# A change to a kernel

A Trainium2 kernel in raw Bass. Each change is traced through the code before it is run; then its result is given, and at the end why.

## The inputs

From the reference program:

~~~python
D_MODEL = 2048
BATCH = 1
SEQ = 256
DEPTH = 1
CHUNK = 64
D_PLE = 256
FOX_HEAD_DIM = 64
FOX_WIDTH = D_MODEL // 2
FOX_HEADS = FOX_WIDTH // FOX_HEAD_DIM
Q_BLOCK = 128
SSD_HEAD_DIM = 64
SSD_WIDTH = D_MODEL // 2
SSD_HEADS = SSD_WIDTH // SSD_HEAD_DIM
SSD_GROUPS = 2
SSD_STATE = 128
SSD_CONV = 4
SSD_CONV_DIM = SSD_WIDTH + 2 * SSD_GROUPS * SSD_STATE
MIX_WIDTH = FOX_WIDTH + SSD_WIDTH
IN_SPLITS = [
    FOX_WIDTH,
    FOX_WIDTH,
    FOX_WIDTH,
    FOX_HEADS,
    SSD_WIDTH,
    SSD_GROUPS * SSD_STATE,
    SSD_GROUPS * SSD_STATE,
    SSD_WIDTH,
    SSD_HEADS,
]
IN_COLS = int(sum(IN_SPLITS))
D_FF = 5632
FFN_CONV = 3
EPS = 1e-6
kernel_name = "hybrid_fox_ssd_convffn_ple"
_drawn_inputs = setup_inputs
def setup_inputs(seed: int = 0) -> dict:
    key = jax.random.key(seed)
    ks = jax.random.split(key, 24)
    f32 = jnp.float32
    def nrm(k, shape, scale):
        return jax.random.normal(k, shape, f32) * scale
    def gain(k, shape):
        return 1.0 + 0.05 * jax.random.normal(k, shape, f32)
    dt0 = jnp.exp(jax.random.uniform(ks[8], (DEPTH, SSD_HEADS), f32,
                                     np.log(1e-3).astype(np.float32), np.log(1e-1).astype(np.float32)))
    dt_bias = dt0 + jnp.log(-jnp.expm1(-dt0))
    return {
        "x": jax.random.normal(ks[0], (BATCH, SEQ, D_MODEL), f32),
        "p": jax.random.normal(ks[1], (DEPTH, BATCH, SEQ, D_PLE), f32),
        "mix_norm_w": gain(ks[2], (DEPTH, D_MODEL)),
        "w_in": nrm(ks[3], (DEPTH, D_MODEL, IN_COLS), D_MODEL ** -0.5),
        "fox_forget_bias": jax.random.uniform(ks[4], (DEPTH, FOX_HEADS), f32, 1.0, 4.0),
        "ssd_conv_w": nrm(ks[5], (DEPTH, SSD_CONV, SSD_CONV_DIM), SSD_CONV ** -0.5),
        "ssd_conv_b": nrm(ks[6], (DEPTH, SSD_CONV_DIM), 0.02),
        "ssd_dt_bias": dt_bias,
        "ssd_A_log": jnp.log(jax.random.uniform(ks[7], (DEPTH, SSD_HEADS), f32, 1.0, 16.0)),
        "ssd_D": gain(ks[9], (DEPTH, SSD_HEADS)),
        "ssd_norm_w": gain(ks[10], (DEPTH, SSD_WIDTH)),
        "w_out": nrm(ks[11], (DEPTH, MIX_WIDTH, D_MODEL), MIX_WIDTH ** -0.5),
        "ffn_norm_w": gain(ks[12], (DEPTH, D_MODEL)),
        "w_gate_up": nrm(ks[13], (DEPTH, D_MODEL, 2 * D_FF), D_MODEL ** -0.5),
        "ffn_conv_w": nrm(ks[14], (DEPTH, FFN_CONV, D_FF), FFN_CONV ** -0.5),
        "ffn_conv_b": nrm(ks[15], (DEPTH, D_FF), 0.02),
        "w_down": nrm(ks[16], (DEPTH, D_FF, D_MODEL), D_FF ** -0.5),
        "ple_norm_w": gain(ks[17], (DEPTH, D_MODEL)),
        "w_ple_gate": nrm(ks[18], (DEPTH, D_MODEL, D_MODEL), D_MODEL ** -0.5),
        "w_ple_proj": nrm(ks[19], (DEPTH, D_PLE, D_MODEL), D_PLE ** -0.5),
        "final_norm_w": gain(ks[20], (D_MODEL,)),
    }
def setup_inputs(seed=0):
    import zlib
    import numpy as np
    out = dict(_drawn_inputs(seed))
    spreads = {}
    factors = {'ssd_conv_b': 3.428, 'ffn_conv_b': 6.964, 'ple_norm_w': 8.0}
    for name, (base, spread) in spreads.items():
        noise = np.random.default_rng([zlib.crc32(name.encode()), seed]).standard_normal(out[name].shape)
        drawn = base * np.exp(spread * noise) if base else spread * noise
        out[name] = __import__('jax').numpy.asarray(drawn.astype(out[name].dtype))
    for name, factor in factors.items():
        out[name] = (out[name] * factor).astype(out[name].dtype)
    return out
~~~

## The kernel

This version passes the check below. Parts that the changes do not touch are left out, as marked.

~~~python
from contextlib import ExitStack
import concourse.bass as bass
from concourse import mybir
F32 = mybir.dt.float32
F32R = mybir.dt.float32r
BF16 = mybir.dt.bfloat16
ALU = mybir.AluOpType
ACT = mybir.ActivationFunctionType
AX_X = mybir.AxisListType.X
P = 128
EPS = 1e-6
MASKED = -1e30
RING = 4
CHUNK = 1024
COLS = 512
# ... lines 16 to 20 left out
def build(nc, x, p, mix_norm_w, w_in, fox_forget_bias, ssd_conv_w, ssd_conv_b, ssd_dt_bias, ssd_A_log,
          ssd_D, ssd_norm_w, w_out, ffn_norm_w, w_gate_up, ffn_conv_w, ffn_conv_b, w_down, ple_norm_w,
          w_ple_gate, w_ple_proj, final_norm_w, out):
    _, T, D = x.shape
    TT = T // P
# ... lines 26 to 29 left out
    HD = W // H
# ... lines 31 to 37 left out
    KC = ssd_conv_w.shape[1]
# ... lines 39 to 41 left out
    KU = KD // 2
# ... lines 43 to 50 left out
    class Group:
        def __init__(self, name, view, col, operand, banks, chunks, by_token=False, cols=COLS):
            self.name, self.view, self.col, self.operand = name, view, col, operand
            self.banks, self.chunks, self.by_token, self.cols = banks, chunks, by_token, cols
            self.wide = cols < COLS
    SET_A, SET_B, SET_C, SET_D = (2, 3), (4, 5), (0, 1), (6, 7)
    KP = KD // 2
# ... lines 58 to 60 left out
    for n, c in in_cols:
        banks = lambda: (SET_A, SET_B)[len(in_groups) % 2]
        if n == "q0" or n[0] == "v":
            in_groups.append(Group(n, win_v, c, "h", banks(), KP, n[0] == "v"))
        else:
            for i in range(2):
                in_groups.append(Group(n + "ab"[i], win_v, c + i * HALF, "h", banks(), KP // 2, cols=HALF))
    wide_names = [g.name for g in in_groups if g.wide]
    assert in_groups[-1].banks == SET_A
    OUT_SETS, DOWN_SETS = (SET_B, SET_A, SET_C, SET_D), (SET_C, SET_A, SET_B, SET_D)
    out_groups = [Group(f"o{i}", wout_v, COLS * i, "mix", b, KP, by_token=True) for i, b in enumerate(OUT_SETS)]
    halves = [(g, 0, KP // 2) for g in range(3)] + [(g, KP // 2, KP) for g in range(3)] + [(3, 0, KP)]
    front = [(g, c) for g in in_groups for c in range(g.chunks)]
    front += [(out_groups[g], c) for g, a, b in halves for c in range(a, b)]
    n_ffn = len(front)
    n_down = n_ffn + NU * KU
    KDN = FT // 2
# ... lines 78 to 83 stand in the diff
        pg = Group(f"pg{i}", wpg_v, COLS * i, "h", GATE_BANKS[i % 2], KP, by_token=True)
        tail += [(pg, c) for c in range(KP)]
        tail.insert(-(KP - PROJ_AT), (Group(f"pp{i}", wpp_v, COLS * i, "p", PROJ_BANKS, 1, by_token=True), 0))
    n_last = n_ple + (NDN - 1) * (KP + 1)
    assert n_ffn % RING == 0 and n_down % RING == 0 and n_ple % RING == 0 and NU % 2 == 0 and KU % RING == 0 and KDN % RING == 2
    X_PIECES = [(0, 1), (1, 2)] + [(a, a + 2) for a in range(2, KD // 2, 2)]
    def last_of(steps, base):
        return {g.name: base + i for i, (g, c) in enumerate(steps)}
    done = last_of(front, 0) | last_of(tail, n_ple)
    ctx = ExitStack()
    with ctx:
        def sb(name, shape, dt=F32):
            return ctx.enter_context(nc.sbuf_tensor(name, shape, dt))
        def sem(name):
            return ctx.enter_context(nc.semaphore(name))
        xtok = sb("xtok", [P, TT, D])
# ... lines 100 to 109 left out
        rms_col = sb("rms_col", [P, TT])
# ... lines 111 to 115 left out
        eps = sb("eps", [P, 1])
        arena = (nc.sbuf_base + 63) // 64 * 64
        top = [0]
        def at(name, shape, dt=F32, offset=None):
            size = 4 if dt != BF16 else 2
            for n in shape[1:]:
                size *= n
            offset = top[0] if offset is None else offset
            top[0] = max(top[0], (offset + size + 31) // 32 * 32)
            assert arena + top[0] <= nc.sbuf_usable_end, (name, arena + top[0], nc.sbuf_usable_end)
            return nc.alloc_sbuf_tensor_at(name, shape, dt, offset=arena + offset)
        K1 = 1024
# ... lines 128 to 166 left out
        for place in (40 * K1, 8 * FT * T):
            turn_blocks.append(at(f"turn_blocks{len(turn_blocks)}", [P, TT, COLS], offset=place))
            turned_cols.append(at(f"turned_cols{len(turned_cols)}", [P, TT * NB, MT, BLK], offset=place + 4 * K1))
        turn_dram = nc.dram_tensor("turn_dram", [TT, P, COLS], F32)
        x_squares = at("x_squares", [P, D], offset=0)
        ptok = at("ptok", [P, TT, DP], offset=56 * K1)
        par_rows = at("par_rows", [P, 3, P], offset=58 * K1)
        mix_rows = at("mix_rows", [KD, P], offset=60 * K1)
        scan_keep, cum = at("scan_keep", [2 * H, T], offset=64 * K1), at("cum", [2 * H, T], offset=65 * K1)
        fd_raw = at("fd_raw", [4 * H, T], offset=66 * K1)
        fdt = at("fdt", [P, 6, TT, 2 * H], offset=70 * K1)
        bias_tok, a_tok = (at(n, [P, 2 * H], offset=70 * K1 + (12 + i) * 8 * H) for i, n in enumerate(("bias_tok", "a_tok")))
        idle_in = at("idle_in", [P, COLS], BF16, offset=72 * K1)
        mixHi, mixLo = at("mixHi", [P, KD, T], F32R, 0), at("mixLo", [P, KD, T], F32R, 16 * K1)
# ... lines 181 to 184 left out
        gate_out = at("gate_out", [P, 2, T])
        silu_g = at("silu_g", [P, 2, T])
        unit_spare = at("unit_spare", [P, COLS])
        flat = lambda t: t[:, :, :].rearrange("p a t -> p (a t)")
        unit_tok, unit_blocks = (flat(sumsq), flat(sq)), (flat(rms), unit_spare[:, :])
        unit_dram = nc.dram_tensor("unit_dram", [TT, P, COLS], F32)
        gate_x = at("gate_x", [P, TT, COLS], offset=16 * K1)
# ... lines 192 to 202 stand in the diff
        o = 2 * KD
        par_ssdn, o = par[:, 0, o:o + WT], o + WT
        par_cb, o = par[:, 0, o:o + CT], o + CT
        par_fb = par[:, 0, o:o + FT]
        par_spans = (o + FT, KC * CT + FT, 2 * FT)
        assert max(par_spans) <= P
        par_cw = [par[:, 1, i * CT:(i + 1) * CT] for i in range(KC)]
        par_fw = [par[:, 1, KC * CT:KC * CT + FT], par[:, 2, 0:FT], par[:, 2, FT:2 * FT]]
        w_landed = [sem(f"w_landed{s}") for s in range(RING)]
        w_hi_made, w_lo_made, w_used = sem("w_hi_made"), sem("w_lo_made"), sem("w_used")
        first_landed, first_hi_made, first_lo_made = map(sem, ("first_landed", "first_hi_made", "first_lo_made"))
        gain_landed, gain_turned, gain_copied = sem("gain_landed"), sem("gain_turned"), sem("gain_copied")
        par_landed, p_landed = sem("par_landed"), sem("p_landed")
        tables_loaded, idle_in_made = sem("tables_loaded"), sem("idle_in_made")
        x_landed = [sem(f"x_landed{j}") for j in range(len(X_PIECES))]
        fd_landed, small_landed, alog_landed = sem("fd_landed"), sem("small_landed"), sem("alog_landed")
        pool_step, consts_made, masks_made = sem("pool_step"), sem("consts_made"), sem("masks_made")
        par_turned, par_copied, p_turned, p_hi_made, p_lo_made = map(
            sem, ("par_turned", "par_copied", "p_turned", "p_hi_made", "p_lo_made"))
        x_turned, x_new = sem("x_turned"), sem("x_new")
        blocks_made, blocks_out, cols_landed = sem("blocks_made"), sem("blocks_out"), sem("cols_landed")
        h_hi_made, h_lo_made = sem("h_hi_made"), sem("h_lo_made")
        x_squared, x_summed, root_made, rms_col_made, rms_spread, rms_made = map(
            sem, ("x_squared", "x_summed", "root_made", "rms_col_made", "rms_spread", "rms_made"))
        dve_evac = sem("dve_evac")
        part_made, part_added, qk_scaled, qk_landed, conv_first = map(
            sem, ("part_made", "part_added", "qk_scaled", "qk_landed", "conv_first"))
        conv_step, silu_made = sem("conv_step"), sem("silu_made")
        xs_turned, xdt_made, xdt_hi_made, xdt_lo_made = map(sem, ("xs_turned", "xdt_made", "xdt_hi_made", "xdt_lo_made"))
        cb_ready, cb_copied = sem("cb_ready"), sem("cb_copied")
        wfd_hi_made, wfd_lo_made, fd_ready, fd_step, fd_abs, fd_exp, a_exp = map(
            sem, ("wfd_hi_made", "wfd_lo_made", "fd_ready", "fd_step", "fd_abs", "fd_exp", "a_exp"))
        fd_copied, fd_turned, falls_made, falls_turned, cum_made, cum_turned = map(
            sem, ("fd_copied", "fd_turned", "falls_made", "falls_turned", "cum_made", "cum_turned"))
        fox_rows_made, dt_copied = sem("fox_rows_made"), sem("dt_copied")
        d_paired = sem("d_paired")
        ssd_rows_made, ssd_rows_out, falls_bounded = sem("ssd_rows_made"), sem("ssd_rows_out"), sem("falls_bounded")
        q_filled, fox_rows_out, fox_rows_landed = sem("q_filled"), sem("fox_rows_out"), sem("fox_rows_landed")
        spread_landed = [sem(f"spread_landed{s}") for s in range(ROWS_AHEAD)]
        v_hi_made, v_lo_made = sem("v_hi_made"), sem("v_lo_made")
        s_ready, max_made, prob_made, inv_made, prob_normed, prob_turned, prob_hi_made, prob_lo_made = map(
            sem, ("s_ready", "max_made", "prob_made", "inv_made", "prob_normed", "prob_turned", "prob_hi_made", "prob_lo_made"))
        o_ready, y_part_made, y_made = map(sem, ("o_ready", "y_part_made", "y_made"))
        decay_made, m_made, m_hi_made, m_lo_made, yo_ready, yo_part_made, y_summed, ys_made = map(
            sem, ("decay_made", "m_made", "m_hi_made", "m_lo_made", "yo_ready", "yo_part_made", "y_summed", "ys_made"))
        z_scaled, z_made, gated, y_squared, y_sums_made, y_root_made, y_rms_made, y_normed = map(
            sem, ("z_scaled", "z_made", "gated", "y_squared", "y_sums_made", "y_root_made", "y_rms_made", "y_normed"))
        mix_hi_made, mix_lo_made = sem("mix_hi_made"), sem("mix_lo_made")
        ffn_step, ffn_silu, ffn_act, ffn_hi, gate_out_free = map(
            sem, ("ffn_step", "ffn_silu", "ffn_act", "ffn_hi", "gate_out_free"))
        unit_left, unit_turned, unit_out, unit_landed = map(
            sem, ("unit_left", "unit_turned", "unit_out", "unit_landed"))
        gain_fin_landed, stored = sem("gain_fin_landed"), sem("stored")
# ... lines 256 to 261 stand in the diff
            if n >= RING:
                sp.wait_ge(w_lo_made, n + RING * q - RING + 1)
            sp.dma_start(w_raw[:, n % RING, :].rearrange("p (a c) -> p a c", a=src.shape[1]), src).then_inc(w_landed[n % RING], 16)
        def load_unit_chunk(sp, n, src, q=0):
            if n >= RING:
                sp.wait_ge(w_lo_made, n + RING * q - RING + 1)
            for a in range(2):
# ... lines 269 to 274 left out
        def parts(n):
            if n_last <= n < n_last + KP - 1:
                return last_hi[:, n - n_last, :], last_lo[:, n - n_last, :]
            return w_hi[:, n % RING, :], w_lo[:, n % RING, :]
        def make_hi(act, n, q=0):
            act.wait_ge(*landed(n, q))
            if RING <= n < n_last:
                act.wait_ge(w_used, n + RING * q - RING + 1)
            elif n >= n_last + KP - 1:
                act.wait_ge(w_used, n_last)
            act.activation(parts(n)[0], w_raw[:, n % RING, :], ACT.Copy).then_inc(w_hi_made, 1)
        def make_lo(dve, n, q=0):
            dve.wait_ge(w_hi_made, n + RING * q + 1)
            hi, lo = parts(n)
            dve.tensor_tensor(lo, w_raw[:, n % RING, :], hi, ALU.subtract).then_inc(w_lo_made, 1)
# ... lines 290 to 292 left out
        def multiply_by_pass(pe, n, tiles, bank_of, hi_made, lo_made, turn=None):
            def one_pass(parts_, part):
                for i, k, m, start, stop in tiles:
                    dst = ps[:, bank_of[m // 2], (m % 2) * T:(m % 2) * T + T]
                    mm = pe.matmul(dst, parts_[:, n % RING, i * P:(i + 1) * P], h_parts[:, k, part, :],
# ... lines 298 to 310 left out
        def multiply_wide(pe, n, both_of, bank_of, first, last, q=0):
            pe.wait_ge(w_lo_made, n + RING * q + 1)
            tiles = CHUNK // P
            for i in range(tiles):
                k, m = divmod(i, len(bank_of))
                both = both_of(k)
                hi, lo = (w[:, n % RING, i * P:(i + 1) * P] for w in (w_hi, w_lo))
                pe.matmul(ps[:, bank_of[m], T:2 * T], lo, both[:, 0, :],
                          start=first and k == 0, stop=False, skip_group_check=True)
                mm = pe.matmul(ps[:, bank_of[m], :], hi, both.rearrange("p b t -> p (b t)"),
                               start=False, stop=last and k == tiles // len(bank_of) - 1, skip_group_check=True)
            return mm.then_inc(w_used, 1)
        def pair_tiles(first, last):
            return [(kk, m, first and kk == 0, last and kk == 1) for kk in range(2) for m in range(MT)]
        UNIT_BANKS = (SET_C, SET_A)
# ... lines 326 to 350 left out
        def carry_back(sp, norm, i):
            n = carried_before(norm, i)
            sp.wait_ge(blocks_out, 16 * (n + 1))
            if i > 0:
                sp.wait_ge(h_lo_made, norm * KD + MT * i)
            by_quarter = turn_dram.rearrange("t (i k) (j c) -> j k (t i) c", k=BLK, j=NB)
            for j in range(NB):
# ... lines 358 to 364 stand in the diff
                return multiply_wide(pe, n, lambda k: h_parts[:, 4 * c + k, :, :], g.banks, first, last)
            pe.wait_ge(w_lo_made, n + 1)
            order = [(kk, t) for t in range(TT) for kk in range(2)] if last else [(kk, t) for kk in range(2) for t in range(TT)]
# ... lines 368 to 383 stand in the diff
        evacuated |= {f"o{i}": (x_new, TT * (i + 1)) for i in range(NDN)}
        evacuated |= {f"dn{i}": (x_new, TT * (NDN + i + 1)) for i in range(NDN)}
        part_freed = {n: (conv_step, CONV_STEPS * i + 1) for i, n in enumerate(n for n in wide_names if n[0] in "bx")}
        qk_names = [n for n in wide_names if n[0] in "qk"]
        part_freed |= {n: (qk_landed, 32 * (i + 1)) for i, n in enumerate(qk_names)}
        part_freed |= {n: (z_scaled, i + 1) for i, n in enumerate(n for n in wide_names if n[0] == "z")}
        def part_of(g):
# ... lines 391 to 395 left out
        def wait_banks(pe, name, banks):
            waits = {}
            for b in banks:
# ... lines 399 to 401 left out
                bank_user[b] = evacuated[name]
# ... lines 403 to 413 left out
        def plan():
# ... lines 415 to 454 left out
            a0 = end["v0"]
# ... lines 456 to 484 left out
        GROUP = KP + 1
# ... lines 486 to 494 left out
        TURN_BANK, SPARE_BANK = 6, 7
        X_BANKS = (0, 1, 6, 7)
        XS_BANKS = (0, 1, 6, 7)
# ... lines 498 to 500 left out
        def _(sp):
            as_rows = lambda a: a.rearrange("(r p) -> r p", p=P)
            x_v = x[0].rearrange("(t p) n -> p t n", p=P)
            for j, (a, b) in enumerate(X_PIECES):
                cols = slice(2 * a * P, 2 * b * P)
# ... lines 506 to 556 left out
            for g in range(NDN):
                n0 = n_down + g * KDN
                cols = slice(g * COLS, (g + 1) * COLS)
                peeled = 14
                for c in range(peeled):
# ... lines 562 to 567 left out
                    elif c == CARRY_OUT:
                        carry_out(sp, 2, g - 1)
                    elif c == CARRY_BACK:
                        carry_back(sp, 2, g - 1)
                    load_chunk(sp, n0 + c, wdn_v[:, 2 * c:2 * c + 2, cols])
                with sp.Fori(0, (KDN - peeled) // RING) as q:
                    for j in range(RING):
                        load_chunk(sp, n0 + peeled + j, wdn_v[:, bass.ds(q * (2 * RING) + 2 * (peeled + j), 2), cols], q)
            for i, (g, c) in enumerate(tail):
                if i == LAST_OUT:
                    carry_out(sp, 2, NDN - 1)
                if i == LAST_BACK:
                    carry_back(sp, 2, NDN - 1)
                load_chunk(sp, n_ple + i, chunk_of(g, c))
# ... lines 582 to 593 stand in the diff
            steps = [0]
            def link(ins):
                steps[0] += 1
                ins.then_inc(pool_step, 1)
            def linked():
                pool.wait_ge(pool_step, steps[0])
            def select(dst, src, keep, fill, base, per_partition, per_column, n):
                return pool.affine_select(out=dst, in_=src, compare_op=keep, fill=fill, base=base,
# ... lines 602 to 608 left out
            pool.memset(eps[:, :], EPS).then_inc(consts_made, 1)
# ... lines 610 to 678 left out
        def _(pe):
# ... lines 680 to 687 left out
            def turn_x(b):
# ... lines 689 to 693 left out
                for kk in range(2):
                    for t in range(TT):
                        k = 2 * b + kk
                        mm = pe.transpose(ps[:, X_BANKS[b % len(X_BANKS)], kk * T + t * P:kk * T + t * P + P],
# ... lines 698 to 715 left out
            def turn_par():
                pe.wait_ge(par_landed, 16 * 12)
                pe.wait_ge(h_lo_made, KD)
                for i, r in enumerate(par_spans):
                    mm = pe.transpose(ps[:, 1, i * P:i * P + r], par_rows[0:r, i, :], ident[0:r, 0:r])
                mm.then_inc(par_turned, 1)
            def turn_p():
                pe.wait_ge(p_landed, 16)
                pe.wait_ge(h_lo_made, KD)
                for kk in range(2):
                    for t in range(TT):
                        mm = pe.transpose(ps[:, 0, kk * T + t * P:kk * T + t * P + P],
                                          ptok[:, t, kk * P:(kk + 1) * P], ident[:, :])
                mm.then_inc(p_turned, 1)
            def spread_rms(norm, bank):
                pe.wait_ge(rms_col_made, norm + 1)
                for t in range(TT):
                    mm = pe.matmul(ps[:, bank, t * P:(t + 1) * P], rms_col[:, t:t + 1].to_broadcast([P, P]), ident[:, :],
# ... lines 734 to 775 left out
            def fox(i):
                if 2 <= i < H + 2:
# ... lines 778 to 781 left out
                    for b in range(3):
                        mm = pe.transpose(ps[:, TURN_BANK, b * P:(b + 1) * P], prob[:, h % 2, b * P:(b + 1) * P], ident[:, :])
                    mm.then_inc(prob_turned, 1)
                if i >= 3:
# ... lines 786 to 791 left out
                    for n, (probs, width, t) in enumerate(VALUE_ORDER):
                        a, b, dst = ((0, T, 0), (T, 3 * P, P))[t]
                        mm = pe.matmul(ps[0:width, s_bank(h + 1), dst:T], v_parts[:, t, h, 0:width], probs[:, h % 2, a:b],
# ... lines 795 to 814 left out
            def ssd(i):
                if i >= 2:
# ... lines 817 to 822 left out
                    for n, (m, width, t) in enumerate(STATE_ORDER):
                        a, b, dst = ((0, T, 0), (T, 3 * P, P))[t]
                        mm = pe.matmul(ps[0:width, s_bank(h), dst:T], xdt_parts[:, t, h, 0:width], m[:, h % 2, a:b],
                                       start=n == 0, stop=n in (1, 3), skip_group_check=True)
                    mm.then_inc(yo_ready, 1)
            def turn_xs(half):
# ... lines 829 to 835 left out
                for t in range(TT):
                    for j in range(WT // 2):
                        mm = pe.transpose(ps[:, XS_BANKS[TT * half + t], j * P:(j + 1) * P],
# ... lines 839 to 863 left out
            def ffn_chunk(n, k, half, q=0):
                pe.wait_ge(w_lo_made, n + RING * q + 1)
                first, last = k == 0, k == KU - 1
                order = [(kk, t) for t in range(TT) for kk in range(2)] if last else [(kk, t) for kk in range(2) for t in range(TT)]
                for kk, t in order:
                    hi, lo = (w[:, n % RING, kk * COLS:(kk + 1) * COLS] for w in (w_hi, w_lo))
                    dst = ps[:, UNIT_BANKS[half][t], :]
# ... lines 871 to 873 left out
                    mm = pe.matmul(dst, b, hi, start=False, stop=last and kk == 1)
                mm.then_inc(w_used, 1)
            for j in range(2):
                for k in range(KU):
                    if j == 0:
                        if k == 0:
                            pe.wait_ge(*evacuated["o2"])
                        pe.wait_ge(h_lo_made, KD + 2 * k + 2)
                    elif k == 0:
                        pe.wait_ge(*evacuated["o1"])
# ... lines 884 to 890 left out
            for g in range(NDN):
                n0 = n_down + g * KDN
                def chunk(j):
                    n = n0 + j
                    first, last = j == 0, j == KDN - 1
                    pe.wait_ge(w_lo_made, n + 1)
                    order = [(kk, t) for t in range(TT) for kk in range(2)] if last else [(kk, t) for kk in range(2) for t in range(TT)]
                    for kk, t in order:
                        a, b = (o_[:, 2 * j + kk, t * P:(t + 1) * P] for o_ in (actHi, actLo))
                        hi, lo = (w[:, n % RING, kk * COLS:(kk + 1) * COLS] for w in (w_hi, w_lo))
                        dst = ps[:, DOWN_SETS[g][t], :]
                        pe.matmul(dst, a, hi, start=first and kk == 0, stop=False)
                        pe.matmul(dst, a, lo, start=False, stop=False)
                        mm = pe.matmul(dst, b, hi, start=False, stop=last and kk == 1)
                    return mm.then_inc(w_used, 1)
# ... lines 906 to 912 left out
            for n, (g, c) in enumerate(tail):
                i = n // GROUP
                if g.name[:2] == "pg" and c == 0:
                    if i < 2:
                        pe.wait_ge(*evacuated[f"dn{i}"])
                    else:
                        pe.wait_ge(ple_sig, TT * (i - 1))
                if g.name[:2] == "pp":
                    if i == 0:
                        pe.wait_ge(*evacuated["dn2"])
                    else:
                        pe.wait_ge(ple_mul, TT * i)
# ... lines 925 to 933 stand in the diff
                return act.activation(dst, src, ACT.Copy, scale=scale)
            def make_h(norm, k, gain):
                if norm > 0:
                    source, landings = carried_x(norm, k)
                    act.wait_ge(cols_landed, landings)
                    copy(by_block(hHi[:, k, :]), source, gain[:, k:k + 1]).then_inc(h_hi_made, 1)
                    return
                source, turn = turned_x(k)
                act.wait_ge(x_turned, turn)
                copy(hHi[:, k, :], source, gain[:, k:k + 1]).then_inc(h_hi_made, 1)
            def square_columns(norm, i):
                for t in range(TT):
# ... lines 946 to 948 left out
                    act.activation(sq[:, :, :], xtok[:, t, i * COLS:(i + 1) * COLS], ACT.Square,
                                   accum_out=x_ssq[:, norm - 1, t, i:i + 1]).then_inc(x_squared, 1)
            def root_x(norm):
                if norm == 0:
                    act.wait_ge(x_squared, TT)
                    act.wait_ge(tables_loaded, 1)
                else:
                    act.wait_ge(x_summed, norm)
                act.activation(root[:, T:T + TT], x_sum[:, norm, :], ACT.Sqrt, bias=eps[:, :], scale=1.0 / D).then_inc(root_made, 1)
            def conv_silu(u):
                act.wait_ge(conv_step, CONV_STEPS * (u + 1))
                dst = bcT[:, 2 * u:2 * u + 2, :] if u < 2 else xsT[:, 2 * (u - 2):2 * (u - 2) + 2, :]
                act.activation(dst, conv_out[:, u % 2, :, :], ACT.Silu).then_inc(silu_made, 1)
            def leave_v(g):
                act.wait_ge(w_used, done[g.name] + 1)
                half = int(g.name[1])
                heads = slice(half * H // 2, (half + 1) * H // 2)
                for t in range(TT):
                    act.activation(v_parts[:, t, heads, 0:HD], ps[:, g.banks[t], :].rearrange("p (h d) -> p h d", d=HD),
                                   ACT.Copy, scale=rms_col[:, t:t + 1]).then_inc(v_hi_made, 1)
# ... lines 969 to 972 left out
            def take_part(g):
                i = wide_names.index(g.name)
                act.wait_ge(w_used, done[g.name] + 1)
# ... lines 976 to 978 left out
            def conv_first_tap(u):
# ... lines 980 to 982 left out
                for e in range(2):
                    ch = conv_channel(u) + e
                    act.activation(conv_out[:, u % 2, e, :], conv_in[:, e, 4:4 + T], ACT.Identity, bias=par_cb[:, ch:ch + 1],
                                   scale=par_cw[KC - 1][:, ch:ch + 1]).then_inc(conv_first, 1)
# ... lines 987 to 1010 left out
            def fox(i):
# ... lines 1012 to 1023 left out
                if i < H:
# ... lines 1025 to 1028 left out
                    for t, (a, b) in enumerate(((0, P), (P, 3 * P))):
                        act.activation(prob[:, h % 2, a:b], prob[:, h % 2, a:b], ACT.Exp, scale=-1.0,
                                       bias=neg_max[:, h, t:t + 1], accum_out=row_sum[:, h, t:t + 1]).then_inc(prob_made, 1)
            def ssd(i):
# ... lines 1033 to 1044 left out
                if i < H:
# ... lines 1046 to 1052 left out
                    for t, (a, b) in enumerate(((0, T), (T, 3 * P))):
                        act.activation(row[:, a:b], row[:, a:b], ACT.Relu, bias=cum_tok[:, t, H + h:H + h + 1],
                                       scale=-1.0).then_inc(falls_bounded, 1)
# ... lines 1056 to 1110 left out
            def ffn_unit_hi(u):
                act.wait_ge(ffn_act, u + 1)
                dst = actHi[:, 2 * u:2 * u + 2, :] if isinstance(u, int) else actHi[:, bass.ds(u * 2, 2), :]
# ... lines 1114 to 1157 left out
            def ple_sigmoid(i, only=(0, 1)):
                for t in only:
                    if t == 0:
                        act.wait_ge(gate_first, i + 1)
                        act.wait_ge(rms_col_made, 3)
                    else:
                        act.wait_ge(w_used, n_ple + GROUP * (i + 1) if i < NDN - 1 else n_last + 1)
                    if i > 0:
                        act.wait_ge(ple_mul, TT * (i - 1) + t + 1)
                    act.activation(pg_sig[:, t, :], ps[:, GATE_BANKS[i % 2][t], :], ACT.Sigmoid,
                                   scale=rms_col[:, t:t + 1]).then_inc(ple_sig, 1)
            def square(i, t):
                act.wait_ge(out_added, TT * i + t + 1)
                if i + t > 0:
                    act.wait_ge(out_squared, TT * i + t)
                act.activation(squares[:, :], xtok[:, t, i * COLS:(i + 1) * COLS], ACT.Square,
                               accum_out=out_ssq[:, t, i:i + 1]).then_inc(out_squared, 1)
            for n in range(len(tail)):
                make_hi(act, n_ple + n)
                if n == LEAD:
                    leave_down(NDN - 1)
                if n == LEAD + 1:
                    root_x(2)
                if n == LAST_H:
                    turn_down(NDN - 1)
                for i in range(NDN - 1):
                    if n == i * GROUP + SIG_AT:
                        ple_sigmoid(i)
# ... lines 1186 to 1205 stand in the diff
                dve.wait_ge(h_hi_made, norm * KD + k // 2 * 2 + 2)
                if norm > 0:
                    dve.scalar_tensor_tensor(by_block(hLo[:, k, :]), carried_x(norm, k)[0], gain[:, k:k + 1], by_block(hHi[:, k, :]),
                                             ALU.mult, ALU.subtract).then_inc(h_lo_made, 1)
                    return
                dve.scalar_tensor_tensor(hLo[:, k, :], turned_x(k)[0], gain[:, k:k + 1], hHi[:, k, :],
                                         ALU.mult, ALU.subtract).then_inc(h_lo_made, 1)
            def add_columns(i, banks):
                for t in range(TT):
                    cols = xtok[:, t, i * COLS:(i + 1) * COLS]
                    dve.tensor_tensor(cols, ps[:, banks[t], :], cols, ALU.add).then_inc(x_new, 1)
            def turn_blocks_of(norm, i):
# ... lines 1218 to 1220 left out
                for t in range(TT):
                    dve.wait_ge(x_new, NDN * TT * (norm - 1) + TT * i + t + 1)
                    dve.transpose(turn_blocks[norm - 1][:, t, :].rearrange("p (j m q) -> p m j q", j=NB, q=BLK),
                                  xtok[:, t, i * COLS:(i + 1) * COLS].rearrange("p (m j k) -> p m j k", j=NB, k=BLK)
                                  ).then_inc(blocks_made, 1)
            def sum_columns(norm):
                dve.wait_ge(x_squared, TT + NDN * TT * norm)
                dve.reduce_sum(x_sum[:, norm, :], x_ssq[:, norm - 1, :, :], AX_X).then_inc(x_summed, 1)
            def invert_root(norm):
                dve.wait_ge(root_made, norm + 1)
                dve.reciprocal(rms_col[:, :], root[:, T:T + TT]).then_inc(rms_col_made, 1)
            def copy_rms(norm, bank):
                dve.wait_ge(rms_spread, norm + 1)
                for j in range(2):
                    ins = dve.tensor_copy(rms[:, j, :], ps[:, bank, 0:T])
                ins.then_inc(rms_made, 1)
                dve.wait_ge(rms_made, norm + 1)
            pair = lambda bank: ps[:, bank, :].rearrange("p (a t) -> p a t", a=2)
            def conv_taps(u, a, b):
                dve.wait_ge(conv_first, 2 * u + 2)
                for back in range(a, b):
                    for e in range(2):
                        dst, src = conv_out[:, u % 2, e, :], conv_in[:, e, 4 - back:4 - back + T]
# ... lines 1244 to 1246 left out
                        dve.scalar_tensor_tensor(dst, src, par_cw[KC - 1 - back][:, ch:ch + 1], dst,
                                                 ALU.mult, ALU.add).then_inc(conv_step, 1)
            def leave_q0():
                dve.wait_ge(w_used, done["q0"] + 1)
                for b in range(2):
                    for e, q in enumerate((qE, qO)):
                        r, k = slice(e * HD, (e + 1) * HD), q_place[e](2 * b)
                        ins = dve.scalar_tensor_tensor(q[r, k:k + 2, :], pair(groups["q0"].banks[b])[r], HD ** -0.5,
                                                       rms[r, :, :], ALU.mult, ALU.mult)
                ins.then_inc(dve_evac, 1)
            def take_part(g):
# ... lines 1258 to 1272 left out
                if g.name[0] == "q":
                    ins = dve.scalar_tensor_tensor(part[:, :, :], part[:, :, :], HD ** -0.5, rms[:, :, :], ALU.mult, ALU.mult)
                elif g.name[0] == "k":
                    ins = dve.tensor_tensor(part[:, :, :], part[:, :, :], rms[:, :, :], ALU.mult)
                else:
                    ins = dve.tensor_tensor(zT[:, k:k + 2, :], part[:, :, :], rms[:, :, :], ALU.mult)
# ... lines 1279 to 1324 left out
            def make_row(attention):
                c = cum[:, :]
                if not attention:
                    by_pair = d_all[:, :].rearrange("p (k e) -> p k e", e=2)
                    for e in range(2):
                        half = slice(e * HD, (e + 1) * HD)
                        ins = dve.tensor_copy(d_pairs[half, :], by_pair[half, :, e])
# ... lines 1332 to 1580 left out
            def gate_projection(i, t):
                dve.wait_ge(ple_sig, TT * i + t + 1)
                if i > 0:
                    dve.wait_ge(out_added, TT * (i - 1) + t + 1)
                dve.tensor_tensor(gate_x[:, t, :], ps[:, PROJ_BANKS[t], :], pg_sig[:, t, :], ALU.mult).then_inc(ple_mul, 1)
            def ple_add(i, t):
                dve.wait_ge(ple_mul, TT * i + t + 1)
                cols = xtok[:, t, i * COLS:(i + 1) * COLS]
                dve.tensor_tensor(cols, cols, gate_x[:, t, :], ALU.add).then_inc(out_added, 1)
            def ple_gain(i, t):
                dve.wait_ge(out_squared, TT * i + t + 1)
                if i + t == 0:
                    dve.wait_ge(gain_fin_landed, 16)
                cols = xtok[:, t, i * COLS:(i + 1) * COLS]
                dve.tensor_tensor(cols, cols, gain_fin[:, i * COLS:(i + 1) * COLS], ALU.mult).then_inc(out_gained, 1)
            for n in range(len(tail)):
                make_lo(dve, n_ple + n)
                if n == LEAD:
                    leave_down(NDN - 1)
                if n == LEAD + 1:
                    sum_columns(2)
                    invert_root(2)
                if n == LAST_H:
                    turn_down(NDN - 1)
                for i in range(NDN - 1):
                    for place, step in ((MUL_AT, gate_projection), (ADD_AT, ple_add), (GAIN_AT, ple_gain)):
# ... lines 1607 to 1629 stand in the diff
def kernel(**inputs):
    import numpy as np
    import concourse.bacc as bacc
    from concourse.bass_utils import run_bass_kernel_spmd
    nc = bacc.Bacc("TRN2", target_bir_lowering=False, num_devices=1)
    arrays, args = {}, []
# ... lines 1636 to 1643 left out
~~~

## The check

Each version is built for the chip and then run in the instruction-level simulator with its race detector on. The run must end, and the outputs must be finite and agree with the reference within bounds. A version can fail by a data race, a semaphore race, a deadlock, NaN or inf, wrong values, a read of memory that it has not written, or a refusal by the build. The simulator fills memory that was never written with NaN and refuses most reads of bytes that still belong to an earlier tile.

## Change 1, to the kernel above

~~~diff
--- before.py
+++ after.py
@@ -78,6 +78,7 @@
     NDN = D // COLS
     n_ple = n_down + NDN * KDN
     PROJ_AT = 6
+    LAST_PIECES = ((0, 0, COLS), (1, 0, COLS // 2), (1, COLS // 2, COLS))
     GATE_BANKS, PROJ_BANKS = (SET_C, SET_A), SET_B
     tail = []
     for i in range(NDN):
@@ -192,11 +193,11 @@
         pg_sig = at("pg_sig", [P, TT, COLS], offset=20 * K1)
         gain_fin = at("gain_fin", [P, D], offset=24 * K1)
         squares = at("squares", [P, COLS], offset=32 * K1)
-        out_ssq = at("out_ssq", [P, TT, NDN], offset=34 * K1)
+        out_ssq = at("out_ssq", [P, TT, NDN + 1], offset=34 * K1)
         last_hi, last_lo = (at(n, [P, KP - 1, CHUNK], F32R, offset=36 * K1 + 4 * CHUNK * (KP - 1) * i)
                             for i, n in enumerate(("last_hi", "last_lo")))
-        out_sum, out_root, out_rms = (at(n, [P, TT], offset=34 * K1 + 128 * (i + 1))
-                                      for i, n in enumerate(("out_sum", "out_root", "out_rms")))
+        out_sum, out_root, out_rms, out_bias = (at(n, [P, TT], offset=34 * K1 + 128 * i)
+                                                for i, n in ((1, "out_sum"), (2, "out_root"), (3, "out_rms"), (5, "out_bias")))
         unread = at("unread", [P, 1], offset=34 * K1 + 512)
         ps = ctx.enter_context(nc.psum_tensor("ps", [P, 8, 512], F32))
         par_ffn, par_ple = (par[:, 0, i * KD:(i + 1) * KD] for i in range(2))
@@ -256,6 +257,7 @@
         gate_first, ple_sig, ple_mul, out_added, out_squared, out_gained = map(
             sem, ("gate_first", "ple_sig", "ple_mul", "out_added", "out_squared", "out_gained"))
         out_sum_made, out_root_made, out_rms_made = map(sem, ("out_sum_made", "out_root_made", "out_rms_made"))
+        half_gated, out_bias_made = sem("half_gated"), sem("out_bias_made")
         out_final, out_final_act = sem("out_final"), sem("out_final_act")
         block = ctx.enter_context(nc.Block())
         def load_chunk(sp, n, src, q=0):
@@ -358,7 +360,7 @@
                 rows_ = slice(j * BLK, (j + 1) * BLK)
                 sp.dma_start(turned_cols[norm - 1][rows_, :, :, :].rearrange("p a m q -> p a (m q)"),
                              by_quarter[j]).then_inc(cols_landed, 16)
-        def multiply_group(pe, n, g, c, only=(0, 1)):
+        def multiply_group(pe, n, g, c, only=(0, 1), a0=0, a1=COLS):
             opHi, opLo = {"h": (hHi, hLo), "mix": (mixHi, mixLo), "p": (pHi, pLo)}[g.operand]
             first, last = c == 0, c == g.chunks - 1
             if g.wide:
@@ -368,16 +370,18 @@
             for i, (kk, t) in enumerate(order):
                 if t not in only:
                     continue
-                hi, lo = (w[:, kk * COLS:(kk + 1) * COLS] for w in parts(n))
-                dst = ps[:, g.banks[t], :]
+                hi, lo = (w[:, kk * COLS + a0:kk * COLS + a1] for w in parts(n))
+                dst = ps[:, g.banks[t], a0:a1]
                 a, b = (o_[:, 2 * c + kk, t * P:(t + 1) * P] for o_ in (opHi, opLo))
                 pe.matmul(dst, a, hi, start=first and kk == 0, stop=False)
                 pe.matmul(dst, a, lo, start=False, stop=False)
                 mm = pe.matmul(dst, b, hi, start=False, stop=last and kk == 1)
                 if g.name[:2] == "pg" and last and i == 1:
                     mm.then_inc(gate_first, 1)
-            if n < n_last or (last and only == (1,)):
+            if n < n_last or (last and only == (1,) and a1 == COLS):
                 mm.then_inc(w_used, 1)
+            elif last and only == (1,):
+                mm.then_inc(half_gated, 1)
         evacuated = {"q0": (dve_evac, 1)} | {n: (part_added, i + 1) for i, n in enumerate(wide_names)}
         evacuated |= {f"v{i}": (v_lo_made, TT * (i + 1)) for i in range(2)}
         NORM = KD // 2
@@ -582,12 +586,17 @@
                 if i == RING:
                     sp.dma_start(gain_fin[:, :], final_norm_w.rearrange("(a n) -> a n", a=1).to_broadcast([P, D])).then_inc(gain_fin_landed, 16)
             out_v = out[0].rearrange("(t p) n -> p t n", p=P)
-            for t in range(TT):
-                for i in range(NDN // 2):
-                    for finished, j in ((out_final, NDN // 2 + i), (out_final_act, i)):
-                        sp.wait_ge(finished, t * (NDN // 2) + i + 1)
-                        cols = slice(j * COLS, (j + 1) * COLS)
-                        sp.dma_start(out_v[:, t, cols], xtok[:, t, cols]).then_inc(stored, 16)
+            def store(finished, count, t, a, b):
+                sp.wait_ge(finished, count)
+                sp.dma_start(out_v[:, t, a:b], xtok[:, t, a:b]).then_inc(stored, 16)
+            last = (NDN - 1) * COLS
+            store(out_final, 1, 0, D // 2, last)
+            store(out_final_act, 1, 0, 0, COLS)
+            store(out_final, 2, 0, last, D)
+            store(out_final_act, 2, 0, COLS, D // 2)
+            store(out_final_act, 3, 1, 0, COLS)
+            store(out_final, 3, 1, D // 2, last + COLS // 2)
+            store(out_final, 4, 1, last + COLS // 2, D)
             sp.wait_ge(stored, 16 * TT * NDN)
         @block.gpsimd
         def _(pool):
@@ -925,9 +934,10 @@
                 if g.name == "pg0":
                     pe.wait_ge(h_lo_made, 2 * KD + 2 * c + 2)
                 multiply_group(pe, n_ple + n, g, c, (0, 1) if i < NDN - 1 or g.name[:2] == "pp" else (0,))
-            for n, (g, c) in enumerate(tail):
-                if n >= len(tail) - GROUP and g.name[:2] == "pg":
-                    multiply_group(pe, n_ple + n, g, c, (1,))
+            for t, a, b in LAST_PIECES[1:]:
+                for n, (g, c) in enumerate(tail):
+                    if n >= len(tail) - GROUP and g.name[:2] == "pg":
+                        multiply_group(pe, n_ple + n, g, c, (t,), a, b)
         @block.scalar
         def _(act):
             def copy(dst, src, scale=1.0):
@@ -1186,20 +1196,49 @@
                     if n == i * GROUP + SQUARE_AT:
                         for t in range(TT):
                             square(i, t)
-            for t in range(TT):
-                ple_sigmoid(NDN - 1, (t,))
+            def last_sigmoid(j):
+                t, a, b = LAST_PIECES[j]
+                act.wait_ge(*((gate_first, NDN), (half_gated, 1), (w_used, n_last + 1))[j])
+                act.wait_ge(ple_mul, TT * (NDN - 2) + t + 1)
+                act.activation(pg_sig[:, t, a:b], ps[:, GATE_BANKS[(NDN - 1) % 2][t], a:b], ACT.Sigmoid,
+                               scale=rms_col[:, t:t + 1]).then_inc(ple_sig, 1)
+            def last_square(j):
+                t, a, b = LAST_PIECES[j]
+                act.wait_ge(out_added, TT * (NDN - 1) + j + 1)
+                act.wait_ge(out_squared, TT * (NDN - 1) + j)
+                act.activation(squares[:, a:b], xtok[:, t, D - COLS + a:D - COLS + b], ACT.Square,
+                               accum_out=out_ssq[:, t, NDN - 1:NDN]).then_inc(out_squared, 1)
+            def load_root(t):
                 act.activation(out_root[:, t:t + 1], eps[:, :], ACT.Sqrt).then_inc(tables_loaded, 1)
-                square(NDN - 1, t)
-                act.wait_ge(out_sum_made, t + 1)
-                act.wait_ge(tables_loaded, 2 + 2 * t)
-                act.activation(out_root[:, t:t + 1], out_sum[:, t:t + 1], ACT.Sqrt, bias=eps[:, :], scale=1.0 / D).then_inc(out_root_made, 1)
-                act.wait_ge(out_gained, TT * (NDN - 1))
-                act.wait_ge(out_rms_made, t + 1)
-                for i in range(NDN // 2):
-                    piece = xtok[:, t, i * COLS:(i + 1) * COLS]
-                    copy(piece, piece, out_rms[:, t:t + 1]).then_inc(out_final_act, 1)
-                if t == 0:
-                    act.activation(unread[:, :], eps[:, :], ACT.Sigmoid).then_inc(tables_loaded, 1)
+            def scale_piece(t, i):
+                piece = xtok[:, t, i * COLS:(i + 1) * COLS]
+                copy(piece, piece, out_rms[:, t:t + 1]).then_inc(out_final_act, 1)
+            last_sigmoid(0)
+            load_root(0)
+            last_square(0)
+            act.wait_ge(out_sum_made, 1)
+            act.wait_ge(tables_loaded, 2)
+            act.activation(out_root[:, 0:1], out_sum[:, 0:1], ACT.Sqrt, bias=eps[:, :], scale=1.0 / D).then_inc(out_root_made, 1)
+            act.wait_ge(out_gained, TT * (NDN - 1))
+            act.wait_ge(out_rms_made, 1)
+            for i in range(NDN // 2):
+                scale_piece(0, i)
+            act.activation(unread[:, :], eps[:, :], ACT.Sigmoid).then_inc(tables_loaded, 1)
+            last_sigmoid(1)
+            last_square(1)
+            last_sigmoid(2)
+            load_root(1)
+            act.wait_ge(out_bias_made, 1)
+            act.wait_ge(tables_loaded, 4)
+            act.wait_ge(out_squared, TT * (NDN - 1) + 3)
+            act.activation(out_root[:, 1:2], out_ssq[:, 1, NDN:NDN + 1], ACT.Sqrt, bias=out_bias[:, 1:2],
+                           scale=1.0 / D).then_inc(out_root_made, 1)
+            act.wait_ge(out_rms_made, 2)
+            for i in range(NDN // 2):
+                scale_piece(1, i)
+            act.wait_ge(out_final_act, 4)
+            act.dma_start(out[0].rearrange("(t p) n -> p t n", p=P)[:, 1, COLS:D // 2],
+                          xtok[:, 1, COLS:D // 2]).then_inc(stored, 16)
         @block.vector
         def _(dve):
             def make_h(norm, k, gain):
@@ -1607,23 +1646,50 @@
                         if n == i * GROUP + place:
                             for t in range(TT):
                                 step(i, t)
-            for t in range(TT):
-                gate_projection(NDN - 1, t)
-                ple_add(NDN - 1, t)
-                dve.wait_ge(out_gained, TT * (NDN - 1))
-                dve.wait_ge(out_squared, TT * (NDN - 1) + t + 1)
-                dve.reduce_sum(out_sum[:, t:t + 1], out_ssq[:, t, :], AX_X).then_inc(out_sum_made, 1)
+            last = D - COLS
+            def last_added(j):
+                t, a, b = LAST_PIECES[j]
+                dve.wait_ge(ple_sig, TT * (NDN - 1) + j + 1)
+                dve.wait_ge(out_added, TT * (NDN - 2) + t + 1)
+                dve.tensor_tensor(gate_x[:, t, a:b], ps[:, PROJ_BANKS[t], a:b], pg_sig[:, t, a:b], ALU.mult).then_inc(ple_mul, 1)
+                dve.wait_ge(ple_mul, TT * (NDN - 1) + j + 1)
+                cols = xtok[:, t, last + a:last + b]
+                dve.tensor_tensor(cols, cols, gate_x[:, t, a:b], ALU.add).then_inc(out_added, 1)
+            def invert_out(t):
                 dve.wait_ge(out_root_made, t + 1)
                 dve.reciprocal(out_rms[:, t:t + 1], out_root[:, t:t + 1]).then_inc(out_rms_made, 1)
                 dve.wait_ge(out_rms_made, t + 1)
-                for i in range(NDN // 2, NDN):
-                    piece = xtok[:, t, i * COLS:(i + 1) * COLS]
-                    if i < NDN - 1:
-                        ins = dve.tensor_scalar(piece, piece, out_rms[:, t:t + 1], None, ALU.mult)
-                    else:
-                        ins = dve.scalar_tensor_tensor(piece, piece, out_rms[:, t:t + 1], gain_fin[:, i * COLS:D],
-                                                       ALU.mult, ALU.mult)
-                    ins.then_inc(out_final, 1)
+            def finish(t, a, b, gain):
+                piece = xtok[:, t, a:b]
+                if not gain:
+                    ins = dve.tensor_scalar(piece, piece, out_rms[:, t:t + 1], None, ALU.mult)
+                else:
+                    ins = dve.scalar_tensor_tensor(piece, piece, out_rms[:, t:t + 1], gain_fin[:, a:b], ALU.mult, ALU.mult)
+                ins.then_inc(out_final, 1)
+            last_added(0)
+            dve.wait_ge(out_gained, TT * (NDN - 1))
+            dve.wait_ge(out_squared, TT * (NDN - 1) + 1)
+            dve.reduce_sum(out_sum[:, 0:1], out_ssq[:, 0, 0:NDN], AX_X).then_inc(out_sum_made, 1)
+            invert_out(0)
+            finish(0, D // 2, last, False)
+            finish(0, last, D, True)
+            t, a, b = LAST_PIECES[1]
+            last_added(1)
+            dve.wait_ge(out_squared, TT * (NDN - 1) + 2)
+            dve.tensor_tensor(xtok[:, t, last + a:last + b], xtok[:, t, last + a:last + b], gain_fin[:, last + a:last + b],
+                              ALU.mult).then_inc(out_gained, 1)
+            dve.reduce_sum(out_sum[:, 1:2], out_ssq[:, 1, 0:NDN], AX_X).then_inc(out_sum_made, 1)
+            dve.wait_ge(out_sum_made, 2)
+            dve.tensor_scalar(out_bias[:, 1:2], out_sum[:, 1:2], 1.0 / D, EPS, ALU.mult, ALU.add).then_inc(out_bias_made, 1)
+            t, a, b = LAST_PIECES[2]
+            last_added(2)
+            dve.wait_ge(out_added, TT * (NDN - 1) + 3)
+            dve.tensor_tensor_reduce(gate_x[:, t, a:b], xtok[:, t, last + a:last + b], xtok[:, t, last + a:last + b], 1.0, 0.0,
+                                     ALU.mult, ALU.add, accum_out=out_ssq[:, t, NDN:NDN + 1]).then_inc(out_squared, 1)
+            invert_out(1)
+            dve.wait_ge(out_gained, TT * (NDN - 1) + 1)
+            finish(1, D // 2, last + a, False)
+            finish(1, last + a, D, True)
 _INS = ["x", "p", "mix_norm_w", "w_in", "fox_forget_bias", "ssd_conv_w", "ssd_conv_b", "ssd_dt_bias", "ssd_A_log",
         "ssd_D", "ssd_norm_w", "w_out", "ffn_norm_w", "w_gate_up", "ffn_conv_w", "ffn_conv_b", "w_down",
         "ple_norm_w", "w_ple_gate", "w_ple_proj", "final_norm_w"]
~~~

### Trace

1. The diff, hunk by hunk (D = 2048, TT = 2, NDN = 4, KP = 8, GROUP = 9, `n_last = n_ple + 27`).
- `LAST_PIECES`: (t 0, 0:512), (t 1, 0:256), (t 1, 256:512).
- `out_ssq` grows to [P, 2, 5]; new `out_bias` at 34K + 640.
- New semaphores `half_gated`, `out_bias_made`.
- `multiply_group` takes a column range `a0:a1` of `ps[:, g.banks[t]]` and of the weights; increments `half_gated` or `w_used`.
- SP: seven stores with new counts on `out_final`, `out_final_act`.
- PE: the t = 1 pass of pg3 runs twice, once per half of the columns.
- ScalarE: `last_sigmoid`, `last_square`, `load_root`, a Sqrt with `out_bias`, and one store of its own.
- VectorE: `last_added`, `invert_out`, `finish`, an early gain, `out_bias`, a `tensor_tensor_reduce` into `out_ssq[:, 1, 4:5]`.

2. SBUF placement. `out_ssq` is 2·5·4 = 40 bytes from 34K, below `out_sum` at 34K + 128. `out_root` +256, `out_rms` +384, `unread` +512 (4 bytes), `out_bias` +640 to +648, below `last_hi` at 36K. No overlap among them.

3. Which banks does PE use for pg3? i = 3, `GATE_BANKS[1] = SET_A = (2, 3)`. The main tail loop runs pg3 with `only=(0,)` into bank 2, and pp3 into `PROJ_BANKS` (4, 5). The new loop then runs:
- piece 1: c = 0..7, `dst = ps[:, 3, 0:256]`, 2 kk × 3 matmuls per chunk, 48 matmuls. At c = 7, `last and only == (1,)` holds with a1 = 256, so `half_gated` becomes 1.
- piece 2: c = 0..7, `dst = ps[:, 3, 256:512]`, 48 matmuls; the last one increments `w_used`, to `n_last + 1`.
Both pieces write bank 3, all 128 partitions.

4. Does the second `start=True` spoil the first half? At piece 2, c = 0, kk = 0 the flag is `first and kk == 0`. The Trainium skill, "PSUM — Partial Sum Buffer", states that such a matmul clears the written-bits of the whole bank but leaves the data. Piece 1's group ended at c = 7 and no later matmul addresses columns 0:256, so those sums stay intact. The values are right.

5. What orders ScalarE's read of bank 3 against PE's piece 2? `last_sigmoid(1)` waits `(half_gated, 1)` and `(ple_mul, TT*(NDN-2) + t + 1 = 6)`, then reads `ps[:, 3, 0:256]`. On PE, the first matmul of piece 2 follows the `half_gated` matmul with one wait only: `pe.wait_ge(w_lo_made, n + 1)`. For c = 0 that count was already met during the t = 0 pass, as were those of all eight chunks. The new loop holds no wait on `ple_sig`. So after `half_gated` fires, PE writes `ps[:, 3, 256:512]` for 48 matmuls while ScalarE is free to read `ps[:, 3, 0:256]`.

6. Could some other wait push the read behind piece 2? ScalarE's earlier waits include `gate_first` 4, `out_added` 7, `out_sum_made` 1, `out_gained` 6, `out_rms_made` 1. All of them trace back to the t = 0 pass through `gate_first`, not to `w_used ≥ n_last + 1`. `make_hi` for the last chunk waits on `w_used` only up to `n_last`. The old code's `act.wait_ge(w_used, ... n_last + 1)` for t = 1 now guards j = 2 alone. Neither direction is ordered. The same PSUM page states that a TensorE write and a ScalarE read on one bank and quadrant collide even at disjoint columns, and that PSUM is to be guarded by bank, not by address. The pair is an unordered bank conflict on every schedule, whether or not the two overlap in time.

7. The other PSUM readers. `last_sigmoid(0)` reads bank 2 after `gate_first` 4, incremented at order index 1 = (kk 1, t 0) of c = 7, the last write to bank 2; PE is then in bank 3. `last_sigmoid(2)` waits for `w_used ≥ n_last + 1`, the last matmul. VectorE's `last_added` reads banks 4 and 5; pp3 precedes pg3's last chunk, and matmuls complete in program order per the Trainium skill, "TensorE: Matmul & The Clock Gate", so `ple_sig` 7 covers it. No other engine touches 4 or 5 then.

8. Semaphore counts. After the loop `ple_sig`, `ple_mul`, `out_added`, `out_squared`, `out_gained` each stand at 6.
- `ple_sig` 7, 8, 9 from j = 0, 1, 2; VectorE waits 6 + j + 1.
- `ple_mul`, `out_added` 7, 8, 9 likewise.
- `out_squared` 7, 8 from ScalarE, 9 from VectorE. Could 9 land before 8? VectorE waits `out_squared ≥ 8` before the early gain, ahead of the reduce, so the order is fixed.
- `tables_loaded`: 2 after `load_root(0)`, 3 after `unread`, 4 after `load_root(1)`, matching the waits 2 and 4.
- `out_final`: 1 (t0 1024:1536), 2 (t0 1536:2048), 3 (t1 1024:1792), 4 (t1 1792:2048); the stores match those ranges.
- `out_final_act` 1..4: t0 0:512, t0 512:1024, t1 0:512, t1 512:1024, the last stored by ScalarE after `wait_ge(out_final_act, 4)`.
- `stored`: 7 + 1 DMAs = 128 = `16 * TT * NDN`, the full total.

9. Deadlock? ScalarE waits `out_bias_made` 1 and `out_squared` 9 after issuing sigmoids 1, 2 and square 1, which are all that VectorE needs to get there. `invert_out(1)` waits `out_root_made` 2, produced next by ScalarE. The chain has no cycle.

10. New reads and their writers. `reduce_sum` now reads `out_ssq[:, t, 0:4]`; column 3 is written by `last_square(0)` and `last_square(1)`, guarded by `out_squared` 7 and 8. `out_ssq[:, 1, 4]` is written by the reduce before the Sqrt (wait 9); `out_ssq[:, 0, 4]` and `out_bias[:, 0]` are never read. `out_bias[:, 1:2]` follows `out_sum_made` 2. The Sqrt gives ssq4/D + sum/D + EPS, the full mean square. Gain: t1 columns 1536:1792 get it early (after their square, wait 8; `finish` waits `out_gained` 7), 1792:2048 get it in `finish`. The reduce overwrites `gate_x[:, 1, 256:512]` after `out_added` 9; `finish(1, last + a, D)` overwrites its input only after `out_root_made` 2, which follows `out_squared` 9. On whether `tensor_tensor_reduce` takes this form, the Trainium skill does not say; its operands are fp32 SBUF from partition 0.

11. Weighing. Counts, written bytes and arithmetic close. One fault stands: `last_sigmoid(1)` reading `ps[:, 3, 0:256]` with nothing ordering it against piece 2's matmuls into `ps[:, 3, 256:512]`. It is present on every schedule. A build refusal of the new reduce would come earlier, but no printed line shows one. The version would pass only if the detector judged PSUM by bytes rather than by bank. The expected first failure is a PSUM bank conflict reported as a data race.

Verdict before the run: it fails with a data race (chance of passing: 12 in 100).

### Result

The version failed with a data race.

~~~text
PsumBankConflict: PSUM bank conflict (core 0): Activation READ(ps) and the earlier PE WRITE(ps) both use PSUM bank 3, partitions 0-31, and nothing orders them: the earlier instruction is PE instruction #5731 and engine Activation is only synchronized with PE instructions through #5711.
Prior Instruction I-5910 :  PE Matmult out=[dt.float32@ps_set+1792:[[4096, 128], [1, 256]]] in=[dt.float32r@last_lo_112_set+3328:[[7168, 128], [1, 256]], dt.float32r@h_parts_set+3200:[[8192, 128], [1, 128]]] start_tensor_calc=False stop_tensor_calc=False tile_size=(128, 128) tile_position=(0, 0) 
Current Instruction I-7634 : ACT Activation wait:S[ple_mul]>=6 out=[dt.float32@pg_sig_107_set+512:[[1024, 128], [1, 256]]] in=[dt.float32@ps_set+1536:[[4096, 128], [1, 256]], 0, dt.float32@rms_col_set+1:[[2, 128], [1, 1]], 0] func=ActivationFunctionType.Sigmoid  update:S[ple_sig]++1
~~~

## Trying a fix

Steps 5 and 6 found this. PE #5731 is a piece 2 matmul into bank 3 (`ps+1792`, columns 256:512); the Activation is `last_sigmoid(1)` reading `ps+1536`, synchronized only through #5711. Piece 2 needs another bank: bank 1, free at `ple_sig` 6, keeps the overlap.

~~~diff
--- before.py
+++ after.py
@@ -81,4 +81,5 @@
     LAST_PIECES = ((0, 0, COLS), (1, 0, COLS // 2), (1, COLS // 2, COLS))
     GATE_BANKS, PROJ_BANKS = (SET_C, SET_A), SET_B
+    last_gate_bank = lambda t, a: GATE_BANKS[(NDN - 1 + (a > 0)) % 2][t]
     tail = []
     for i in range(NDN):
@@ -372,5 +373,5 @@
                     continue
                 hi, lo = (w[:, kk * COLS + a0:kk * COLS + a1] for w in parts(n))
-                dst = ps[:, g.banks[t], a0:a1]
+                dst = ps[:, last_gate_bank(t, a0) if a0 > 0 else g.banks[t], a0:a1]
                 a, b = (o_[:, 2 * c + kk, t * P:(t + 1) * P] for o_ in (opHi, opLo))
                 pe.matmul(dst, a, hi, start=first and kk == 0, stop=False)
@@ -936,4 +937,6 @@
                 multiply_group(pe, n_ple + n, g, c, (0, 1) if i < NDN - 1 or g.name[:2] == "pp" else (0,))
             for t, a, b in LAST_PIECES[1:]:
+                if a > 0:
+                    pe.wait_ge(ple_sig, TT * (NDN - 1))
                 for n, (g, c) in enumerate(tail):
                     if n >= len(tail) - GROUP and g.name[:2] == "pg":
@@ -1201,5 +1204,5 @@
                 act.wait_ge(*((gate_first, NDN), (half_gated, 1), (w_used, n_last + 1))[j])
                 act.wait_ge(ple_mul, TT * (NDN - 2) + t + 1)
-                act.activation(pg_sig[:, t, a:b], ps[:, GATE_BANKS[(NDN - 1) % 2][t], a:b], ACT.Sigmoid,
+                act.activation(pg_sig[:, t, a:b], ps[:, last_gate_bank(t, a), a:b], ACT.Sigmoid,
                                scale=rms_col[:, t:t + 1]).then_inc(ple_sig, 1)
             def last_square(j):
~~~

Piece 2 and `last_sigmoid(2)` both move to bank 1, whose pg2 sums have been read once `ple_sig` is 6; `last_sigmoid(1)` keeps bank 3 alone. The new wait cannot close a cycle, since those six sigmoids need no piece 2 matmul, and increment 7 follows them on ScalarE. The remaining risk is a fault the conflict hid, such as the form or accumulator of `tensor_tensor_reduce`; the printed counts close. Chance of passing: 85 in 100.

The patched version passed the check.

The run confirms that bank 1 closes the conflict and that the counts and `tensor_tensor_reduce` hold; the patched version was not run on a chip. The patch cures the fault and gives up none of the overlap. Its new `ple_sig` wait adds no order: before pp3, PE already waits `ple_mul` ≥ 6, and `gate_projection(2, 1)` follows `ple_sig` 6. No run tested the bank change without that wait. No other place needs mending.

## Why change 1 failed

The rule comes from the Trainium skill, "PSUM — Partial Sum Buffer": a TensorE write and a ScalarE read in one bank and quadrant collide even at disjoint columns. The kernel before the change read pg3's t = 1 sums in bank 3 only after `w_used` reached `n_last + 1`, the last matmul.

By that page, an overlap on a chip raises `PSUM_COLLISION` (status 1004) and the reader mostly gets wrong data; not run.

The trace in hindsight. Steps 5 and 6 decided it. Step 6 has one false claim, "All of them trace back to the t = 0 pass through `gate_first`": `out_gained` 6 comes from `ple_gain(2, 1)`, behind `ple_sigmoid(2)`'s wait on `w_used` ≥ `n_ple + 27` = `n_last`. That precedes piece 2 as well, so the finding stands. Step 8's `tables_loaded` count and its starting values of 6 rested partly on left-out lines. The results settle step 11's doubts: the build accepts `tensor_tensor_reduce`, the detector judges PSUM by bank, and the patched version shows no second fault behind the first.

To carry over. When a matmul group is split by columns so that another engine can read the first part early, check which bank the later part writes: the same bank and quadrant needs the read to wait for its last matmul, or the later matmuls to wait for the read, and a different bank needs those matmuls ordered after that bank's previous reader, by a new wait or one already there.
